# Transformer block with stick-breaking and top-k sparse attention plus squared-ReLU MLP

A Trainium2 kernel in raw Bass, and a series of changes to it. Each change is traced through the code, then its result is given.

The kernel gives each engine one instruction stream, and explicit semaphores order the streams against each other. The sync queue loads weight slabs into four `raw` slots. ScalarE and VectorE cut each slab into a float32r high part and a remainder, so that TensorE can multiply in three passes. Four of the five projection groups (KVI, QSB, KSB, QSA) have heads normalised and are turned by `turn` and `turned`; VSB is copied to `v_sb`. Between them, 24 index logits are scored into `topmask` and reduced by `topk_steps` to the mask for the sparse branch. The stick-breaking heads, the sparse heads, the gates, the output projection and a four-group feed-forward follow, with PSUM banks and SBUF buffers reused under counted waits.

## The inputs

The reference program's inputs, by name, type and shape:

~~~text
x: float32 [1, 512, 1024]
norm_mix: float32 [1, 1024]
w_in: float32 [1, 1024, 4648]
q_norm_sb: float32 [1, 64]
k_norm_sb: float32 [1, 64]
q_norm_sa: float32 [1, 64]
k_norm_sa: float32 [1, 64]
w_branch_sb: float32 [1, 512, 1024]
w_branch_sa: float32 [1, 512, 1024]
w_out: float32 [1, 1024, 1024]
norm_mlp: float32 [1, 1024]
w_ff1: float32 [1, 1024, 4096]
w_ff2: float32 [1, 4096, 1024]
~~~

## The kernel

This version passes the check below. Parts that the changes do not touch are left out, as marked.

~~~python
from contextlib import ExitStack
import concourse.bass as bass
from concourse import mybir
ALU = mybir.AluOpType
ACT = mybir.ActivationFunctionType
AX = mybir.AxisListType
F32 = mybir.dt.float32
F32R = mybir.dt.float32r
I32 = mybir.dt.int32
BF16 = mybir.dt.bfloat16
P = 128
S = 512
D = 1024
FF = 4 * D
TB = S // P
KD = D // P
HD = 64
SBH = 8
SAH, SAKV = 8, 2
GQ = SAH // SAKV
IXH, IXD = 8, 32
TOPK = min(256, S // 4)
EPS = 1e-6
MASKED = -1e30
TAKEN = -3e38
C_QSB, C_KSB, C_VSB, C_QSA, C_KVI = 0, 512, 1024, 1536, 2048
C_KW = 2560
C_GATE = 2600
RAW, CUT, SLAB = 4, 2, 2048
GROUPS = [C_KVI, C_QSB, C_KSB, C_QSA, C_VSB]
KVI, QSB, KSB, QSA, VSB = range(5)
SL_PROJ = 0
SL_GATE = SL_PROJ + 2 * len(GROUPS)
SL_BR = SL_GATE + 8
SL_OUT = SL_BR + 4
SL_FF = SL_OUT + 4
FG = 4
SL_END = SL_FF + 8 * FG
ZCOL = [0, 512, 1024, 896]
ZW = 1280
WARM = (8, 27)
def block_kernel(nc, x, norm_mix, w_in, q_norm_sb, k_norm_sb, q_norm_sa, k_norm_sa,
                 w_branch_sb, w_branch_sa, w_out, norm_mlp, w_ff1, w_ff2, out):
    ctx = ExitStack()
    with ctx:
        def sb(name, shape, dt, where=ctx):
            return where.enter_context(nc.sbuf_tensor(name, shape, dt))
        def sem(name):
            return ctx.enter_context(nc.semaphore(name))
# ... lines 50 to 103 left out
        def slot(j, n=1):
            return gates[:, j:j + n, :].rearrange("p a b -> p (a b)")
        x_tok = gates[:, 0:8, :].rearrange("p (m a) b -> p m (a b)", m=TB)
        xres = x_tok
        SQ = 8
        def rows_t(u):
            return slot((10 if u < 8 else 12) + u % 2)
# ... lines 111 to 122 left out
        MOFF = [0, 128, 384, 768]
# ... lines 124 to 129 left out
        ps = ctx.enter_context(nc.psum_tensor("ps", [P, 8 * S], F32))
        def bank(j, a=0, b=S):
            return ps[:, j * S + a:j * S + b]
# ... lines 133 to 160 left out
        def rows(w, r0, nk, c0, nc_):
            return w[r0:r0 + nk * P, c0:c0 + nc_].rearrange("(k p) c -> p k c", p=P)
        x_d = x[0]
        win, wsb, wsa, wout, wf1, wf2 = w_in[0], w_branch_sb[0], w_branch_sa[0], w_out[0], w_ff1[0], w_ff2[0]
        def slab_source(i):
# ... lines 166 to 184 left out
            return [(0, P, 4, rows(wf2, 1024 * g + half * 512, 4, n * 512, 512))]
        def slab_arrived(i):
            n = sum(len(slab_source(j)) for j in range(i % RAW, i + 1, RAW))
            return raw_in[i % RAW], 16 * n
        def slab_used(i):
            if i < SL_GATE:
                g, half = divmod(i - SL_PROJ, 2)
                return (proj_done, 4 * g + 4) if half or g == 0 else (half_done, g)
            if i < SL_BR:
                return gate_done, 2 * (i - SL_GATE) + 2
            if i < SL_OUT:
                return br_done, 4 * (i - SL_BR) + 4
            if i < SL_FF:
                n, half = divmod(i - SL_OUT, 2)
                return (wo_done, 4 * n + 4) if half or n == 1 else (half_done, len(GROUPS))
            g, j = divmod(i - SL_FF, 8)
            if j < 4:
                return f1_done, 8 * g + 2 * j + 2
            n, half = divmod(j - 4, 2)
            return (f2_done, 8 * g + 4 * n + 4) if half else (half_done, len(GROUPS) + 2 * g + n + 1)
        def cut_slot(i, part, k, nk):
            w = SLAB // nk
            slab = part[:, i % CUT, :]
            if i == SL_FF:
                slab = cut3_hi if part is cut_hi else cut3_lo
            return slab[:, k * w:(k + 1) * w]
        def act_cut(i, part=0, parts=1):
            if part == 0:
                nc.scalar.wait_ge(*slab_arrived(i))
                if i >= CUT and i != SL_FF:
                    nc.scalar.wait_ge(*slab_used(i - CUT))
            w = SLAB // parts
            cut = nc.scalar.activation(cut_slot(i, cut_hi, part, parts), raw[:, i % RAW, part * w:(part + 1) * w], ACT.Copy)
            if part == parts - 1:
                cut.then_inc(hi_done, 1)
        def dve_cut(i, part=0, parts=1):
            nc.vector.wait_ge(hi_done, i + 1)
            w = SLAB // parts
            cut = nc.vector.tensor_tensor(cut_slot(i, cut_lo, part, parts), raw[:, i % RAW, part * w:(part + 1) * w],
                                          cut_slot(i, cut_hi, part, parts).bitcast(F32), ALU.subtract)
            if part == parts - 1:
                cut.then_inc(lo_done, 1)
        def stationary_weights(i, k, nk, col, dst, rhs_hi, rhs_lo, start, stop):
            w_hi = cut_slot(i, cut_hi, k, nk)[:, col:col + P]
            w_lo = cut_slot(i, cut_lo, k, nk)[:, col:col + P]
            nc.tensor.matmul(dst, w_hi, rhs_hi, start=start, stop=False)
            nc.tensor.matmul(dst, w_hi, rhs_lo, start=False, stop=False)
            return nc.tensor.matmul(dst, w_lo, rhs_hi, start=False, stop=stop)
        def moving_weights(i, k, dst, l_hi, l_lo, start, stop):
            w_hi, w_lo = cut_slot(i, cut_hi, k, 4), cut_slot(i, cut_lo, k, 4)
            nc.tensor.matmul(dst, l_hi, w_hi, start=start, stop=False)
            nc.tensor.matmul(dst, l_hi, w_lo, start=False, stop=False)
            return nc.tensor.matmul(dst, l_lo, w_hi, start=False, stop=stop)
        def sa_head(n):
            r, g = divmod(n % 8, SAKV)
            return GQ * g + r
        block = ctx.enter_context(nc.Block())
        @block.sync
        def _(sp):
            def load(i):
                if i >= RAW:
                    sp.wait_ge(lo_done, i - RAW + 1)
                for p0, np_, nk, src in slab_source(i):
                    dst = raw[p0:p0 + np_, i % RAW, :].rearrange("p (k c) -> p k c", k=nk)
                    sp.dma_start(dst, src).then_inc(raw_in[i % RAW], 16)
            sp.dma_start(x_tok[:, 0, :], x_d[0:P, :]).then_inc(x_in[0], 16)
            sp.dma_start(gain_rows[0:8, :], norm_mix[0].rearrange("(a b) -> a b", b=P)).then_inc(gains_in, 16)
            sp.dma_start(gain_rows[8:16, :], norm_mlp[0].rearrange("(a b) -> a b", b=P)).then_inc(gains_in, 16)
            for j, g in enumerate((q_norm_sb, k_norm_sb, q_norm_sa, k_norm_sa)):
                sp.dma_start(gain_rows[16 + j:17 + j, :].rearrange("o (a b) -> o a b", b=HD),
                             g.unsqueeze(1).to_broadcast([1, 2, HD])).then_inc(gains_in, 16)
            load(0)
            sp.dma_start(x_tok[:, 1, :], x_d[P:2 * P, :]).then_inc(x_in[1], 16)
            load(1)
            for m in range(2, TB):
                sp.dma_start(x_tok[:, m, :], x_d[m * P:(m + 1) * P, :]).then_inc(x_in[m], 16)
            sp.dma_start(kw_raw, rows(win, 0, 8, C_KW, 40)).then_inc(kw_in, 16)
            for i in range(2, 6):
                load(i)
            sp.wait_ge(kix_out, 1)
            for quad in range(4):
                p = slice(IXD * quad, IXD * quad + IXD)
                sp.dma_start(k_in[p, :], k_parts[quad % 2][0:IXD, :].bitcast(F32)).then_inc(ix_stacked, 16)
            sp.wait_ge(tr_out, 4)
            for quad in range(4):
                p = slice(IXD * quad, IXD * quad + IXD)
                for h in range(4):
                    sp.dma_start(q_in[p, h::4, :],
                                 q_parts[quad // 2][IXD * h:IXD * h + IXD, :, :].bitcast(F32)).then_inc(ix_stacked, 16)
            for i in range(6, SL_OUT + 4):
                load(i)
            for m in range(TB):
                sp.wait_ge(mg_cut, 4 * (m // 2) + 4)
                sp.dma_start(xres[:, m, :], x_d[m * P:(m + 1) * P, :]).then_inc(x2_in[m], 16)
            for i in range(SL_OUT + 4, SL_END):
                load(i)
            for n in range(2):
                for m in range(TB):
                    sp.wait_ge(f2_out, 8 * (FG - 1) + 4 * n + m + 1)
                    sp.dma_start(out[0, m * P:(m + 1) * P, n * 512:(n + 1) * 512],
                                 xres[:, m, n * 512:(n + 1) * 512]).then_inc(y_out, 16)
            sp.wait_ge(y_out, 16 * 8)
        @block.gpsimd
        def _(pool):
            count = [0]
            def link(ins):
                count[0] += 1
                ins.then_inc(pool_self, 1)
                pool.wait_ge(pool_self, count[0])
# ... lines 294 to 304 left out
            def rows_rsqrt(m):
                pool.wait_ge(row_sq, m + 1)
                link(pool.tensor_scalar(row_ms[:, m:m + 1], row_ss[:, m:m + 1], 1.0 / D, EPS, ALU.mult, ALU.add))
                pool.tensor_tensor(row_r[:, m:m + 1], row_ms[:, m:m + 1], minus_half[:, 0:1],
                                   ALU.pow).then_inc(row_ready, 1)
# ... lines 310 to 312 left out
            for g in range(4):
                nh = 2 if g == KVI else 8
                for m in range(TB):
                    if g == KVI and m == 2:
                        pool.memset(kz_sa[:, :, :], 0.0).then_inc(q_zero, 1)
                    if g == KSB and m != 2:
                        b = (1, 2, None, 3)[m]
                        pool.wait_ge(score_done, 8 * b)
                        diag = topmask[b][:, b * P:(b + 1) * P]
                        pool.affine_select(out=diag, in_=diag, compare_op=ALU.is_ge, fill=MASKED, base=0,
# ... lines 323 to 338 left out
            for n in range(32):
# ... lines 340 to 343 left out
                if n % 8 == 0:
                    if b:
                        pool.wait_ge(mask_ready, b)
                    link(pool.tensor_scalar(bias, dist[:, (3 - b) * P:S], -0.5, None, ALU.mult))
                    pool.tensor_tensor(bias, bias, topmask[b], ALU.add).then_inc(bias_done, 1)
                else:
                    pool.wait_ge(bias_done, n)
                    pool.tensor_scalar(bias, sa_bias[(n - 1) % 4][:, 0:w], 2.0 ** (sa_head(n - 1) - sa_head(n)), None,
                                       ALU.mult).then_inc(bias_done, 1)
            for f in range(8):
                pool.wait_ge(br_out, 8 * (f // 4) + 4 + f % 4 + 1)
                pool.tensor_tensor(gates[:, f, :], gates[:, f, :], gates[:, 8 + f, :], ALU.add).then_inc(mg_sum, 1)
            for m in range(TB):
                rows_rsqrt(TB + m)
            for c in range(FF // P):
                pool.wait_ge(f1_hi, c + 1)
                pool.tensor_tensor(a_lo[:, c % KD, :], ff_sq[c % 2], a_hi[:, c % KD, :].bitcast(F32),
                                   ALU.subtract).then_inc(f1_cut, 1)
        @block.scalar
        def _(act):
            A = nc.scalar.activation
            def norm_square(m, src, junk):
                A(junk, src, ACT.Square, accum_out=row_ss[:, m:m + 1]).then_inc(row_sq, 1)
            def norm_hi(u, dst):
                m, hf = divmod(u % 8, 2)
                act.wait_ge(nt_gained, u + 1)
                A(dst[:, 4 * hf:4 * hf + 4, m * P:(m + 1) * P],
                  rows_t(u).rearrange("p (a b) -> p a b", a=4), ACT.Copy).then_inc(nt_hi, 1)
            nc.scalar.preload_act_table_set("natural_log_exp_and_others")
            for m in range(TB):
# ... lines 374 to 377 left out
                if m == 0:
                    act.wait_ge(gain_t, 1)
                    A(gain[:, :], bank(7, 0, 20), ACT.Copy).then_inc(gain_ready, 1)
                    norm_hi(0, a_hi)
                    norm_hi(1, a_hi)
# ... lines 383 to 390 left out
            for j in (16, 18):
                A(gain[:, j:j + 1], gain[:, j:j + 1], ACT.Copy, scale=HD ** -0.5).then_inc(gain_ready, 1)
            act.wait_ge(kw_in, 16)
            A(kw_hi, kw_raw, ACT.Copy).then_inc(kw_hi_done, 1)
            def square(n):
                g, m = divmod(n, TB)
                act.wait_ge(proj_done, n + 1)
                if n >= 1:
                    act.wait_ge(ss_done, n)
                w = P if g == KVI else S
                A(slot(2)[:, 0:w], bank(m, 0, w), ACT.Square).then_inc(sq_done, 1)
            def turned(n):
                g, m = divmod(n, TB)
                act.wait_ge(tr_done, n + 1)
                b, t = 4 + n % 2, slice(m * P, (m + 1) * P)
                if g == KVI:
                    for q in range(2):
                        p = slice(64 * q, 64 * q + 64)
                        A(kz_sa[p, q, t], bank(b, 0, P)[p, :], ACT.Copy, scale=gain[p, 19:20])
                    A(q_parts[0][:, :, t], bank(b, P, 3 * P).rearrange("p (a b) -> p a b", a=2),
                      ACT.Copy).then_inc(qix_hi, 1)
                elif g == QSB:
                    for q in range(2):
                        p = slice(64 * q, 64 * q + 64)
                        ins = A(qz_sb[p, q::2, t], bank(b)[p, :].rearrange("p (a b) -> p a b", a=4), ACT.Copy,
                                scale=gain[p, 16:17])
                    ins.then_inc(tr_out, 1)
                else:
                    dst, gj = {KSB: (kT_sb, 17), QSA: (qT_sa, 18)}[g]
                    A(dst[:, :, t], bank(b).rearrange("p (a b) -> p a b", a=4), ACT.Copy,
                      scale=gain[:, gj:gj + 1]).then_inc(tr_out, 1)
            def index_start():
                act.wait_ge(wT_done, 1)
                A(w_tok[:, :, :], bank(7, 0, TB * IXH).rearrange("p (a b) -> p a b", a=TB), ACT.Copy,
                  scale=IXH ** -0.5).then_inc(w_ready, 1)
                act.wait_ge(ix_stacked, 20 * 16)
                A(q_stack[:, 0:4, :], q_in[:, 0:4, :], ACT.Copy).then_inc(ix_ready, 1)
            def index_relus(part):
                for u in range(4 * part, 4 * part + 4):
                    w = (u // 8 + 2) * P
                    act.wait_ge(rel_done, u + 1)
                    if u >= 2:
                        act.wait_ge(score_done, u - 1)
                    A(rel[u % 2][:, 0:w], bank(6 + u % 2, 0, w), ACT.Relu, scale=IXD ** -0.5).then_inc(relu_done, 1)
            for g in range(5):
                if g == KVI:
                    for m in range(3):
                        square(m)
                else:
                    if g == QSB:
                        act.wait_ge(gain_ready, 3)
                        act.wait_ge(q_zero, 1)
                    if g == KSB:
                        act.wait_ge(q_zero, 2)
                    for m in range(TB):
                        if g == KSB and m == 2:
                            index_start()
                        if g == KSB and m >= 2:
                            index_relus(m - 2)
                        turned(4 * (g - 1) + m)
                act_cut(2 * g + 2)
                if g < 4:
                    for m in range(3 if g == KVI else 0, TB):
                        if g == KSB:
                            index_relus(2 + m)
                        square(4 * g + m)
                act_cut(2 * g + 3)
            def zset(h):
                return ps[:, 3 * (h % 2) * S:3 * (h % 2) * S + ZW]
            def log_part(h):
                act.wait_ge(z_done, h + 1)
                if h >= 2:
                    act.wait_ge(tri_done, h - 1)
                buf = lg[:, h % 2, :]
                A(buf, zset(h), ACT.Abs).then_inc(act_self, 1)
                act.wait_ge(act_self, 2 * h + 1)
                A(buf, buf, ACT.Exp, scale=-1.0).then_inc(act_self, 1)
                act.wait_ge(act_self, 2 * h + 2)
                A(buf, buf, ACT.Ln, bias=1.0).then_inc(ln_done, 1)
            def gate_out(f):
                act.wait_ge(gate_done, f + 1)
                A(gates[:, f, :], bank(7), ACT.Exp, scale=-1.0).then_inc(gate_exp, 1)
            glns = [0]
            def gate_sigmoid(f):
                act.wait_ge(gate_exp, f + 1)
                A(gates[:, f, :], gates[:, f, :], ACT.Ln, bias=1.0).then_inc(gate_ln, 1)
                glns[0] += 1
                act.wait_ge(gate_ln, glns[0])
                A(gates[:, f, :], gates[:, f, :], ACT.Exp, scale=-1.0).then_inc(gsb_ready if f < 8 else gsa_ready, 1)
            log_part(0)
            for h in range(SBH):
# ... lines 482 to 490 left out
            for n in range(32 + 2):
# ... lines 492 to 496 left out
                if n >= 2:
# ... lines 498 to 504 left out
                    A(pT[u % 2][:, q % 2, 0:b + 1, q % 4 // 2, :],
                      bank(2 + q % 2, 0, (b + 1) * P).rearrange("p (a b) -> p a b", b=P), ACT.Copy).then_inc(pt_out, 1)
                    if q % 4 == 3 and q < 31:
                        gate_out(8 + q // 4)
# ... lines 509 to 517 left out
            for c in range(8):
                if c == 4:
                    act.wait_ge(osa_out, 8)
                A(b_hi[:, c, :], (oT_sb if c < 4 else qT_sa)[:, c % 4, :], ACT.Copy).then_inc(o_hi, 1)
            gate_out(15)
            gate_sigmoid(15)
# ... lines 524 to 544 left out
            def ff1_hidden(c):
                act.wait_ge(f1_done, c + 1)
                A(ff_relu[c % 2], bank(6 + c % 2), ACT.Relu).then_inc(f1_relu, 1)
                act.wait_ge(f1_sq, c + 1)
                A(a_hi[:, c % KD, :], ff_sq[c % 2], ACT.Copy).then_inc(f1_hi, 1)
# ... lines 550 to 558 left out
        def _(dve):
            count = [0]
            def link(ins):
                count[0] += 1
                ins.then_inc(dve_self, 1)
                dve.wait_ge(dve_self, count[0])
            V = nc.vector
# ... lines 566 to 571 left out
            def norm_scale(m, dst, src):
                dve.wait_ge(row_ready, m + 1)
                V.tensor_scalar(dst, src, row_r[:, m:m + 1], None, ALU.mult).then_inc(row_scaled, 1)
            def norm_gain(u, g0):
                hf = u % 2
                dve.wait_ge(nt_done, u + 1)
                if u >= 2:
                    dve.wait_ge(nt_cut, u - 1)
                V.tensor_tensor(rows_t(u).rearrange("p (a b) -> p a b", a=4),
                                bank(4 + u % 2).rearrange("p (a b) -> p a b", a=4),
                                gain[:, g0 + 4 * hf:g0 + 4 * hf + 4].unsqueeze(2).to_broadcast([P, 4, P]),
                                ALU.mult).then_inc(nt_gained, 1)
            def norm_lo(u, hi, lo):
                m, hf = divmod(u % 8, 2)
                at = (slice(None), slice(4 * hf, 4 * hf + 4), slice(m * P, (m + 1) * P))
                dve.wait_ge(nt_hi, u + 1)
                V.tensor_tensor(lo[at], rows_t(u).rearrange("p (a b) -> p a b", a=4), hi[at].bitcast(F32),
                                ALU.subtract).then_inc(nt_cut, 1)
            def norm_block(m, g0, hi, lo):
                for u in (2 * m, 2 * m + 1):
                    norm_gain(u, g0)
                for u in (2 * m, 2 * m + 1):
                    norm_lo(u, hi, lo)
# ... lines 595 to 604 left out
            dve.wait_ge(kw_hi_done, 1)
            V.tensor_tensor(kw_lo, kw_raw, kw_hi.bitcast(F32), ALU.subtract).then_inc(kw_cut, 1)
            def topk_steps():
                for b in range(1, TB):
                    dve.wait_ge(causal_done, b)
                    for r in range(TOPK // 8):
                        link(V.max(best8[:, :], topmask[b]))
                        link(V.match_replace(out=topmask[b], in_to_replace=best8[:, :], in_values=topmask[b],
                                             imm_value=TAKEN))
                        yield
                    V.tensor_scalar(topmask[b], topmask[b], TAKEN * 0.5, MASKED, ALU.is_gt, ALU.mult).then_inc(mask_ready, 1)
                    yield
            steps = topk_steps()
            def topk(n):
                for _ in range(n):
                    next(steps, None)
            def head_sums(n):
                g, m = divmod(n, TB)
                nh = 2 if g == KVI else 8
                dve.wait_ge(sq_done, n + 1)
                if n >= 2:
                    dve.wait_ge(hr_done, n - 1)
                V.tensor_reduce(head_ss[:, n % 2, 0:nh], slot(2)[:, 0:nh * HD].rearrange("p (h d) -> p h d", d=HD),
                                AX.X, ALU.add).then_inc(ss_done, 1)
            def head_scaled(n):
                g, m = divmod(n, TB)
                nh = 2 if g == KVI else 8
                if n >= 2:
                    dve.wait_ge(tr_done, n - 1)
                dve.wait_ge(hr_done, n + 1)
                r = head_r[:, n % 2, 0:nh]
                if g == KVI:
                    V.tensor_copy(v_sa[:, m, :], bank(m, P, 2 * P))
                    V.tensor_copy(tok[n % 2][:, P:3 * P], bank(m, 2 * P, 4 * P))
                if g == QSA:
                    V.tensor_tensor(tok[n % 2].rearrange("p (r g d) -> p g r d", g=2, d=HD),
                                    bank(m).rearrange("p (g r d) -> p g r d", g=2, d=HD),
                                    r.rearrange("p (g r) -> p g r", g=2).unsqueeze(3).to_broadcast([P, 2, 4, HD]),
                                    ALU.mult).then_inc(proj_out, 1)
                else:
                    V.tensor_tensor(tok[n % 2][:, 0:nh * HD].rearrange("p (h d) -> p h d", d=HD),
                                    bank(m, 0, nh * HD).rearrange("p (h d) -> p h d", d=HD),
                                    r.unsqueeze(2).to_broadcast([P, nh, HD]), ALU.mult).then_inc(proj_out, 1)
            def index_scores(part):
                for u in range(4 * part, 4 * part + 4):
                    b, h = u // 8 + 1, u % 8
                    dve.wait_ge(relu_done, u + 1)
                    src, wgt = rel[u % 2][:, 0:(b + 1) * P], w_tok[:, b, h:h + 1]
                    if h == 0:
                        V.tensor_scalar(topmask[b], src, wgt, None, ALU.mult).then_inc(score_done, 1)
                    else:
                        dve.wait_ge(score_done, u)
                        V.scalar_tensor_tensor(out=topmask[b], in0=src, scalar=wgt, in1=topmask[b],
                                               op0=ALU.mult, op1=ALU.add).then_inc(score_done, 1)
            for g in range(5):
                if g == KVI:
                    head_sums(0)
                    head_scaled(0)
                    head_sums(1)
                    head_scaled(1)
                    head_sums(2)
                if g == QSB:
                    for m in range(TB):
                        dve.wait_ge(qix_hi, m + 1)
                        t = slice(m * P, (m + 1) * P)
                        V.tensor_tensor(q_parts[1][:, :, t], bank(4 + m % 2, P, 3 * P).rearrange("p (a b) -> p a b", a=2),
                                        q_parts[0][:, :, t].bitcast(F32), ALU.subtract).then_inc(tr_out, 1)
                if g == KSB:
                    dve.wait_ge(ix_stacked, 20 * 16)
                    V.tensor_copy(k_stack[:, :], k_in)
                    V.tensor_copy(q_stack[:, 4:8, :], q_in[:, 4:8, :]).then_inc(ix_ready, 1)
                    dve.wait_ge(w_ready, 1)
                    index_scores(0)
                    index_scores(1)
                dve_cut(2 * g + 2)
                if g < 4:
                    if g == KVI:
                        dve.wait_ge(kix_done, 1)
                        link(V.tensor_copy(k_parts[0][0:IXD, :], bank(6)[0:IXD, :]))
                        V.tensor_tensor(k_parts[1][0:IXD, :], bank(6)[0:IXD, :], k_parts[0][0:IXD, :].bitcast(F32),
                                        ALU.subtract)
                        V.tensor_copy(kw_sb[32:40, :], bank(6)[32:40, :]).then_inc(kix_out, 1)
                    if g == KSB:
                        for m in range(TB):
                            index_scores(2 + m)
                            if m < 3:
                                head_sums(4 * g + m)
                            if m in (1, 2):
                                head_scaled(4 * g + m - 1)
                    for m in range(2 if g in (KVI, KSB) else 0, TB):
                        if g in (QSB, QSA) or m == 3:
                            head_sums(4 * g + m)
                        if g >= KSB:
                            topk(1)
                        head_scaled(4 * g + m)
                else:
                    for m in range(TB):
                        dve.wait_ge(proj_done, 16 + m + 1)
                        V.tensor_copy(v_sb[:, m, :], bank(m)).then_inc(proj_out, 1)
                        topk(1)
# ... lines 705 to 707 left out
            def zset(h):
                return ps[:, 3 * (h % 2) * S:3 * (h % 2) * S + ZW]
            def softplus(h):
                buf = lg[:, h % 2, :]
                dve.wait_ge(ln_done, h + 1)
                link(V.scalar_tensor_tensor(out=buf, in0=zset(h), scalar=0.0, in1=buf, op0=ALU.max, op1=ALU.add))
                if h >= 1:
                    dve.wait_ge(tri_done, h)
                link(V.tensor_copy(sp_hi[:, :], buf))
                V.tensor_tensor(sp_lo[:, :], buf, sp_hi[:, :].bitcast(F32), ALU.subtract).then_inc(sp_done, 1)
            def sa_values_out(u):
                b, rp = divmod(u, 2)
                dve.wait_ge(pv_done, u + 1)
                V.tensor_copy(qT_sa[:, 2 * rp:2 * rp + 2, b * P:(b + 1) * P],
                              bank(4 + u % 2, 0, 2 * P).rearrange("p (a b) -> p a b", a=2)).then_inc(osa_out, 1)
            def sa_logits(n):
                w, j = (n // 8 + 1) * P, n % 4
                dve.wait_ge(s_done, n + 1)
                dve.wait_ge(bias_done, n + 1)
                dve.wait_ge(tri_done, 7 if n < 2 else 8)
                if n >= 4:
                    dve.wait_ge(pt_done, n - 3)
                V.tensor_tensor_reduce(out=sa_s[j][:, 0:w], in0=bank(n % 2, 0, w), in1=sa_bias[j][:, 0:w],
                                       scale=-1.0, scalar=3.0e38, op0=ALU.add, op1=ALU.min,
                                       accum_out=snmax[:, j:j + 1]).then_inc(smax_done, 1)
            def pair_out(c):
                dve.wait_ge(av_done, c + 1)
                V.tensor_copy(oT_sb[:, c, :], bank(6)).then_inc(osb_out, 1)
            for h in range(SBH):
                softplus(h)
                if h % 2 == 0 and h:
                    dve_cut(SL_GATE + 1 + h // 2)
                topk(2 if h == 0 else 3)
                if h % 2 == 0 and h:
                    pair_out(h // 2 - 1)
            sa_logits(0)
            sa_logits(1)
            for n in range(2, 32 + 2):
                if n == 4:
                    pair_out(3)
                if n < 32:
                    sa_logits(n)
                q = n - 2
                w, j = (q // 8 + 1) * P, q % 4
                dve.wait_ge(p_done, q + 1)
                link(V.reciprocal(rcp_l[:, j:j + 1], sum_p[:, j:j + 1]))
                V.tensor_scalar(sa_s[j][:, 0:w], sa_s[j][:, 0:w], rcp_l[:, j:j + 1], None, ALU.mult).then_inc(pn_done, 1)
                topk(0 if n < 8 else 1 if n < 20 else 60)
                if n % 8 in (5, 6) and n < 32:
                    dve_cut(SL_GATE + 5 + n // 8, n % 8 - 5, 2)
                if n >= 8 and n % 4 == 0:
                    sa_values_out(n // 4 - 2)
            sa_values_out(7)
            for c in range(8):
                dve.wait_ge(o_hi, c + 1)
                V.tensor_tensor(b_lo[:, c, :], (oT_sb if c < 4 else qT_sa)[:, c % 4, :],
                                b_hi[:, c, :].bitcast(F32), ALU.subtract).then_inc(o_cut, 1)
            dve_cut(SL_BR + 1)
            for q in range(4):
                dve_cut(SL_BR + 2 + q)
                dve.wait_ge(*((gsb_ready, 8) if q % 2 == 0 else (gsa_ready, 4 * (q // 2) + 4)))
                for j in range(4):
                    f = 8 * (q % 2) + 4 * (q // 2) + j
                    dve.wait_ge(br_done, 4 * q + j + 1)
                    V.tensor_tensor(gates[:, f, :], bank(4 * (q % 2) + j), gates[:, f, :], ALU.mult).then_inc(br_out, 1)
                if q % 2:
                    for j in range(4):
                        f = 4 * (q // 2) + j
                        dve.wait_ge(mg_hi, f + 1)
                        V.tensor_tensor(a_lo[:, f, :], gates[:, f, :], a_hi[:, f, :].bitcast(F32),
                                        ALU.subtract).then_inc(mg_cut, 1)
            def add_to_x(n, m):
                part = xres[:, m, n * 512:(n + 1) * 512]
                return V.tensor_tensor(part, bank(m), part, ALU.add)
# ... lines 782 to 796 left out
            def ff1_square(c):
                dve.wait_ge(f1_relu, c + 1)
                if c >= 2:
                    dve.wait_ge(f1_cut, c - 1)
                V.scalar_tensor_tensor(out=ff_sq[c % 2], in0=bank(6 + c % 2), scalar=0.0, in1=ff_relu[c % 2],
                                       op0=ALU.max, op1=ALU.mult).then_inc(f1_sq, 1)
            for g in range(FG):
                for j in range(8):
# ... lines 805 to 816 left out
        def _(pe):
            T = nc.tensor
            def norm_turn(m, src):
                pe.wait_ge(row_scaled, m + 1)
                for hf in range(2):
                    u = 2 * m + hf
                    if u >= 2:
                        pe.wait_ge(nt_gained, u - 1)
                    for k in range(4):
                        t = T.transpose(bank(4 + u % 2, k * P, (k + 1) * P),
                                        src[:, (4 * hf + k) * P:(4 * hf + k + 1) * P], ident[:, :])
                    t.then_inc(nt_done, 1)
            def keep_warm(n):
                for _ in range(n):
                    T.matmul(bank(6), ident_b, cold_b[:, :], start=True, stop=True)
# ... lines 832 to 834 left out
            pe.wait_ge(gains_in, 96)
            T.transpose(bank(7, 0, 20), gain_rows[:, :], ident[0:20, 0:20]).then_inc(gain_t, 1)
            def slab_ready(i):
                pe.wait_ge(lo_done, i + 1)
            def project_part(g, half, m, between=None):
                for k in range(4):
                    kk, t = 4 * half + k, slice(m * P, (m + 1) * P)
                    mm = moving_weights(SL_PROJ + 2 * g + half, k, bank(m), a_hi[:, kk, t], a_lo[:, kk, t],
                                        start=(kk == 0), stop=(kk == 7))
                    if between is not None:
                        between(k)
                return mm
            def project(g, half, index=False):
                slab_ready(SL_PROJ + 2 * g + half)
                for m in range(TB):
                    if half == 0:
                        pe.wait_ge(proj_out, 4 * (g - 1) + m + 1)
                    u0 = 4 * (4 * half + m - 2)
                    if index and u0 == 0:
                        pe.wait_ge(ix_ready, 2)
                        pe.wait_ge(w_ready, 1)
                    mm = project_part(g, half, m, (lambda k: index_logits(u0 + k)) if index and u0 >= 0 else None)
                    if half == 1:
                        mm.then_inc(proj_done, 1)
                    elif m == TB - 1:
                        mm.then_inc(half_done, 1)
                    if half == 0:
                        turn(4 * (g - 1) + m)
            def turn(n):
                g, m = divmod(n, TB)
                pe.wait_ge(proj_out, n + 1)
                if n >= 2:
                    pe.wait_ge(tr_out, n - 1)
                for k in range(3 if g == KVI else 4):
                    t = T.transpose(bank(4 + n % 2, k * P, (k + 1) * P), tok[n % 2][:, k * P:(k + 1) * P], ident[:, :])
                t.then_inc(tr_done, 1)
# ... lines 871 to 873 left out
            for m in range(TB):
# ... lines 875 to 880 left out
                if m == 1:
                    norm_turn(2, x_tok[:, 2, :])
                project_part(KVI, 1, m).then_inc(proj_done, 1)
                if m == 1:
                    norm_turn(3, x_tok[:, 3, :])
            pe.wait_ge(kw_cut, 1)
            for k in range(KD):
                T.matmul(bank(6)[0:40, :], kw_hi[:, k, :], a_hi[:, k, :], start=(k == 0), stop=False)
                T.matmul(bank(6)[0:40, :], kw_hi[:, k, :], a_lo[:, k, :], start=False, stop=False)
                mm = T.matmul(bank(6)[0:40, :], kw_lo[:, k, :], a_hi[:, k, :], start=False, stop=(k == KD - 1))
            mm.then_inc(kix_done, 1)
            def index_weights():
                pe.wait_ge(kix_out, 1)
                for m in range(TB):
                    t = T.transpose(bank(7, m * IXH, (m + 1) * IXH), kw_sb[32:40, m * P:(m + 1) * P], ident[32:40, 32:40])
                t.then_inc(wT_done, 1)
            def index_logits(u):
                b, h = u // 8 + 1, u % 8
                if u >= 2:
                    pe.wait_ge(relu_done, u - 1)
                T.matmul(bank(6 + u % 2, 0, (b + 1) * P), q_stack[:, h, b * P:(b + 1) * P],
                         k_stack[:, 0:(b + 1) * P], start=True, stop=True).then_inc(rel_done, 1)
            for g in range(1, 5):
                if g == KSB:
                    index_weights()
                project(g, 0, g == KSB)
                project(g, 1, g == KSB)
            def zt(h, i, t0=None):
                t0 = i if t0 is None else t0
                a = 3 * (h % 2) * S + ZCOL[i]
                return ps[:, a + (t0 - i) * P:a + (4 - i) * P]
            def logits(h):
                c = h // 2
                if h >= 2:
                    pe.wait_ge(a_done, h - 1)
                for i in range(4):
                    T.matmul(zt(h, i), kT_sb[:, c, i * P:(i + 1) * P], qz_sb[:, h, i * P:S],
                             start=(i != 3), stop=False, skip_group_check=True)
                    mm = T.matmul(zt(h, i)[:, 0:P], ident_b, mask_b, start=False, stop=False, skip_group_check=True)
                mm.then_inc(z_done, 1)
            def sum_later(h):
                pe.wait_ge(sp_done, h + 1)
                for i in range(4):
                    for j in range(i, 4):
# ... lines 925 to 929 left out
                        for part in (sp_hi, sp_lo):
                            mm = T.matmul(zt(h, i, j), tri_r if i == j else ones_r, part[:, a:a + (4 - j) * P],
                                          start=False, stop=False, skip_group_check=True)
                mm.then_inc(tri_done, 1)
            def weighted_values(c):
                pe.wait_ge(a_done, 2 * c + 2)
                if c >= 1:
                    pe.wait_ge(osb_out, c)
                for i in range(4):
                    for h in (2 * c, 2 * c + 1):
                        p0 = 64 * (h % 2)
                        mm = T.matmul(bank(6, i * P, S)[p0:p0 + 64, :], v_sb[:, i, h * HD:(h + 1) * HD],
                                      weights[h % 2][:, ZCOL[i]:ZCOL[i] + (4 - i) * P], start=(i == 0), stop=(i == 3),
                                      skip_group_check=True)
                mm.then_inc(av_done, 1)
            def gate(f, k0=0, k1=KD):
                i = SL_GATE + f // 2
                if k0 == 0:
                    slab_ready(i)
                    if f >= 1:
                        pe.wait_ge(gate_exp, f)
                for k in range(k0, k1):
                    mm = stationary_weights(i, k, KD, (f % 2) * P, bank(7), a_hi[:, k, :], a_lo[:, k, :],
                                            start=(k == 0), stop=(k == KD - 1))
                if k1 == KD:
                    mm.then_inc(gate_done, 1)
            def sa_scores(n):
                b = n // 8
                r, g = divmod(n % 8, SAKV)
                if n >= 2:
                    pe.wait_ge(smax_done, n - 1)
                T.matmul(bank(n % 2, 0, (b + 1) * P), qT_sa[:, r, b * P:(b + 1) * P],
                         kz_sa[:, g, 0:(b + 1) * P], start=True, stop=True).then_inc(s_done, 1)
            pe.wait_ge(const_cut, 1)
            pe.wait_ge(tr_out, 16)
            pe.wait_ge(proj_out, 19)
            pe.wait_ge(score_done, 24)
            logits(0)
            for h in range(SBH):
# ... lines 969 to 981 left out
            def sa_turn(n):
                b = n // 8
                pe.wait_ge(pn_done, n + 1)
                if n >= 2:
                    pe.wait_ge(pt_out, n - 1)
                for i in range(b + 1):
                    t = T.transpose(bank(2 + n % 2, i * P, (i + 1) * P), sa_s[n % 4][:, i * P:(i + 1) * P], ident[:, :])
                t.then_inc(pt_done, 1)
            def sa_values(u):
                b = u // 2
                pe.wait_ge(pt_out, 4 * u + 4)
                if u >= 2:
                    pe.wait_ge(osa_out, u - 1)
                for i in range(b + 1):
                    for g in range(SAKV):
                        mm = T.matmul(bank(4 + u % 2, 0, 2 * P)[64 * g:64 * g + 64, :], v_sa[:, i, 64 * g:64 * g + 64],
                                      pT[u % 2][:, g, i], start=(i == 0), stop=(i == b))
                mm.then_inc(pv_done, 1)
# ... lines 1000 to 1028 left out
            def out_part(n, half, m):
                for k in range(4):
                    kk, t = 4 * half + k, slice(m * P, (m + 1) * P)
                    if n == 0 and m == 0:
                        pe.wait_ge(mg_cut, kk + 1)
                    mm = moving_weights(SL_OUT + 2 * n + half, k, bank(m), a_hi[:, kk, t], a_lo[:, kk, t],
                                        start=(kk == 0), stop=(kk == 7))
                return mm
# ... lines 1037 to 1055 left out
            def ff1_part(c, t0, t1):
                for k in range(KD):
                    mm = stationary_weights(SL_FF + 8 * (c // 8) + c % 8 // 2, k, KD, (c % 2) * P,
                                            bank(6 + c % 2, t0, t1), b_hi[:, k, t0:t1], b_lo[:, k, t0:t1],
                                            start=(k == 0), stop=(k == KD - 1))
                return mm
# ... lines 1062 to 1097 left out
_INS = ["x", "norm_mix", "w_in", "q_norm_sb", "k_norm_sb", "q_norm_sa", "k_norm_sa",
        "w_branch_sb", "w_branch_sa", "w_out", "norm_mlp", "w_ff1", "w_ff2"]
_OUTS = [((1, S, D), "float32")]
def kernel(**inputs):
# ... lines 1102 to 1107 left out
    for name in _INS:
        a = _np.ascontiguousarray(inputs[name])
        arrays[f"in_{name}_dram"] = a
        args.append(nc.dram_tensor(f"in_{name}_dram", a.shape, _mybir.dt.from_np(a.dtype), kind="ExternalInput").ap())
    for i, (shape, dtype) in enumerate(_OUTS):
        dt = _mybir.dt.from_np(_np.dtype(dtype))
        args.append(nc.dram_tensor(f"out_{i}_dram", shape, dt, kind="ExternalOutput").ap())
# ... lines 1115 to 1119 left out
~~~

## The check

Each version is built for the chip and then run in the instruction-level simulator with its race detector on. The run must end, and the outputs must be finite and agree with the reference within bounds. A version can fail by a data race (a PSUM bank conflict among them), a semaphore race, a deadlock, NaN or inf, wrong values, a read of memory that it has not written, or a refusal by the build. The simulator fills memory that was never written with NaN and refuses most reads of bytes that still belong to an earlier tile.

## Change 1, to the kernel above

~~~diff
--- before.py
+++ after.py
@@ -419,14 +419,8 @@
                     dst, gj = {KSB: (kT_sb, 17), QSA: (qT_sa, 18)}[g]
                     A(dst[:, :, t], bank(b).rearrange("p (a b) -> p a b", a=4), ACT.Copy,
                       scale=gain[:, gj:gj + 1]).then_inc(tr_out, 1)
-            def index_start():
-                act.wait_ge(wT_done, 1)
-                A(w_tok[:, :, :], bank(7, 0, TB * IXH).rearrange("p (a b) -> p a b", a=TB), ACT.Copy,
-                  scale=IXH ** -0.5).then_inc(w_ready, 1)
-                act.wait_ge(ix_stacked, 20 * 16)
-                A(q_stack[:, 0:4, :], q_in[:, 0:4, :], ACT.Copy).then_inc(ix_ready, 1)
             def index_relus(part):
-                for u in range(4 * part, 4 * part + 4):
+                for u in range(3 * part, 3 * part + 3):
                     w = (u // 8 + 2) * P
                     act.wait_ge(rel_done, u + 1)
                     if u >= 2:
@@ -442,17 +436,20 @@
                         act.wait_ge(q_zero, 1)
                     if g == KSB:
                         act.wait_ge(q_zero, 2)
+                        act.wait_ge(wT_done, 1)
+                        A(w_tok[:, :, :], bank(7, 0, TB * IXH).rearrange("p (a b) -> p a b", a=TB), ACT.Copy,
+                          scale=IXH ** -0.5).then_inc(w_ready, 1)
+                        act.wait_ge(ix_stacked, 20 * 16)
+                        A(q_stack[:, 0:4, :], q_in[:, 0:4, :], ACT.Copy).then_inc(ix_ready, 1)
                     for m in range(TB):
-                        if g == KSB and m == 2:
-                            index_start()
-                        if g == KSB and m >= 2:
-                            index_relus(m - 2)
+                        if g == KSB:
+                            index_relus(m)
                         turned(4 * (g - 1) + m)
                 act_cut(2 * g + 2)
                 if g < 4:
                     for m in range(3 if g == KVI else 0, TB):
                         if g == KSB:
-                            index_relus(2 + m)
+                            index_relus(TB + m)
                         square(4 * g + m)
                 act_cut(2 * g + 3)
             def zset(h):
@@ -646,7 +643,7 @@
                                     bank(m, 0, nh * HD).rearrange("p (h d) -> p h d", d=HD),
                                     r.unsqueeze(2).to_broadcast([P, nh, HD]), ALU.mult).then_inc(proj_out, 1)
             def index_scores(part):
-                for u in range(4 * part, 4 * part + 4):
+                for u in range(3 * part, 3 * part + 3):
                     b, h = u // 8 + 1, u % 8
                     dve.wait_ge(relu_done, u + 1)
                     src, wgt = rel[u % 2][:, 0:(b + 1) * P], w_tok[:, b, h:h + 1]
@@ -674,8 +671,8 @@
                     V.tensor_copy(k_stack[:, :], k_in)
                     V.tensor_copy(q_stack[:, 4:8, :], q_in[:, 4:8, :]).then_inc(ix_ready, 1)
                     dve.wait_ge(w_ready, 1)
-                    index_scores(0)
-                    index_scores(1)
+                    for part in range(4):
+                        index_scores(part)
                 dve_cut(2 * g + 2)
                 if g < 4:
                     if g == KVI:
@@ -685,12 +682,12 @@
                                         ALU.subtract)
                         V.tensor_copy(kw_sb[32:40, :], bank(6)[32:40, :]).then_inc(kix_out, 1)
                     if g == KSB:
-                        for m in range(TB):
-                            index_scores(2 + m)
-                            if m < 3:
-                                head_sums(4 * g + m)
-                            if m in (1, 2):
-                                head_scaled(4 * g + m - 1)
+                        for part in range(4, 8):
+                            index_scores(part)
+                            if part < 7:
+                                head_sums(4 * g + part - 4)
+                            if part in (5, 6):
+                                head_scaled(4 * g + part - 5)
                     for m in range(2 if g in (KVI, KSB) else 0, TB):
                         if g in (QSB, QSA) or m == 3:
                             head_sums(4 * g + m)
@@ -841,19 +838,15 @@
                     kk, t = 4 * half + k, slice(m * P, (m + 1) * P)
                     mm = moving_weights(SL_PROJ + 2 * g + half, k, bank(m), a_hi[:, kk, t], a_lo[:, kk, t],
                                         start=(kk == 0), stop=(kk == 7))
-                    if between is not None:
+                    if between is not None and k < 3:
                         between(k)
                 return mm
-            def project(g, half, index=False):
+            def project(g, half, between=None):
                 slab_ready(SL_PROJ + 2 * g + half)
                 for m in range(TB):
                     if half == 0:
                         pe.wait_ge(proj_out, 4 * (g - 1) + m + 1)
-                    u0 = 4 * (4 * half + m - 2)
-                    if index and u0 == 0:
-                        pe.wait_ge(ix_ready, 2)
-                        pe.wait_ge(w_ready, 1)
-                    mm = project_part(g, half, m, (lambda k: index_logits(u0 + k)) if index and u0 >= 0 else None)
+                    mm = project_part(g, half, m, between and (lambda k: between(12 * half + 3 * m + k)))
                     if half == 1:
                         mm.then_inc(proj_done, 1)
                     elif m == TB - 1:
@@ -894,6 +887,9 @@
                 for m in range(TB):
                     t = T.transpose(bank(7, m * IXH, (m + 1) * IXH), kw_sb[32:40, m * P:(m + 1) * P], ident[32:40, 32:40])
                 t.then_inc(wT_done, 1)
+                pe.wait_ge(tr_out, 4)
+                pe.wait_ge(ix_ready, 2)
+                pe.wait_ge(w_ready, 1)
             def index_logits(u):
                 b, h = u // 8 + 1, u % 8
                 if u >= 2:
@@ -903,8 +899,8 @@
             for g in range(1, 5):
                 if g == KSB:
                     index_weights()
-                project(g, 0, g == KSB)
-                project(g, 1, g == KSB)
+                project(g, 0, index_logits if g == KSB else None)
+                project(g, 1, index_logits if g == KSB else None)
             def zt(h, i, t0=None):
                 t0 = i if t0 is None else t0
                 a = 3 * (h % 2) * S + ZCOL[i]
~~~

The 24 index logits, relus and scores are spread three per token block over both halves of the KSB projection, and their waits move ahead of it. Two things are to be checked: whether numbering and order of `rel_done`, `relu_done` and `score_done` agree across engines, and whether `ix_ready` and `w_ready` reach the counts `index_weights` awaits without needing any later `turn`.

The logits are numbered `12 * half + 3 * m + k` with k below 3, so TensorE raises `rel_done` for u = 0 to 23 in order. ScalarE runs `index_relus` and VectorE runs `index_scores` for parts 0 to 7, three each. `relu_done` and `score_done` therefore count the same u, and the numbering agrees.

`index_weights` now holds `pe.wait_ge(ix_ready, 2)`, ahead of KSB's `project`. One increment is ScalarE's copy. The other is VectorE's copy of `q_in[:, 4:8, :]`, in its `g == KSB` pass. Before that, VectorE must finish its QSB pass, `head_scaled(4)` to `head_scaled(7)`. `head_scaled(6)` waits for `tr_done` at n - 1 = 5. TensorE made turns 0 to 3 in the first half of QSB, so `tr_done` is 4. `turn(4)` lies in the first half of KSB, behind the `ix_ready` wait.

TensorE thus holds at `ix_ready` 1 of 2 for VectorE, and VectorE holds at `tr_done` 4 of 5 for TensorE. Neither moves again.

Verdict: it deadlocks.

Result: the version deadlocked.

~~~text
DeadlockException: Deadlock detected!
simulate(): machine quiescent with 12 timeline(s) still parked — deadlock:
  Core 0: DVE waits for PE, PE waits for DVE.
  Core 0: DVE is stuck at I-1550 (EventSemaphore, just before kernel.py:642): tr_done (Sem140) is 4 and must be >= 5. PE I-3017 (Matmult, kernel.py:862) would add 1, but comes 21 instructions after I-2994, where PE is stuck; 11 more instructions would add to it.
  Core 0: PE is stuck at I-2994 (EventSemaphore, just before kernel.py:235): ix_ready (Sem154) is 1 and must be >= 2. DVE I-1562 (TensorCopy, kernel.py:672) would add 1, but comes 8 instructions after I-1550, where DVE is stuck.
[cut]
~~~

## Change 2, to the kernel above

~~~diff
--- before.py
+++ after.py
@@ -663,36 +663,32 @@
                     head_sums(1)
                     head_scaled(1)
                     head_sums(2)
+                if g != QSB:
+                    dve_cut(2 * g + 2)
                 if g == QSB:
-                    for m in range(TB):
-                        dve.wait_ge(qix_hi, m + 1)
-                        t = slice(m * P, (m + 1) * P)
-                        V.tensor_tensor(q_parts[1][:, :, t], bank(4 + m % 2, P, 3 * P).rearrange("p (a b) -> p a b", a=2),
-                                        q_parts[0][:, :, t].bitcast(F32), ALU.subtract).then_inc(tr_out, 1)
-                if g == KSB:
-                    dve.wait_ge(ix_stacked, 20 * 16)
-                    V.tensor_copy(k_stack[:, :], k_in)
-                    V.tensor_copy(q_stack[:, 4:8, :], q_in[:, 4:8, :]).then_inc(ix_ready, 1)
                     dve.wait_ge(w_ready, 1)
-                    index_scores(0)
-                    index_scores(1)
-                dve_cut(2 * g + 2)
+                    for u in range(24):
+                        b, h = u // 8 + 1, u % 8
+                        dve.wait_ge(relu_done, u + 1)
+                        src, wgt = rel[u % 2][:, 0:(b + 1) * P], w_tok[:, b, h:h + 1]
+                        if h == 0:
+                            V.tensor_scalar(topmask[b], src, wgt, None, ALU.mult).then_inc(score_done, 1)
+                        else:
+                            dve.wait_ge(score_done, u)
+                            V.scalar_tensor_tensor(out=topmask[b], in0=src, scalar=wgt, in1=topmask[b],
+                                                   op0=ALU.mult, op1=ALU.add).then_inc(score_done, 1)
+                        if u == 1:
+                            dve_cut(2 * g + 2)
+                        if u % 6 == 5 and u < 18:
+                            head_sums(4 * g + u // 6)
+                        if u in (9, 15):
+                            head_scaled(4 * g + u // 6 - 1)
                 if g < 4:
                     if g == KVI:
                         dve.wait_ge(kix_done, 1)
-                        link(V.tensor_copy(k_parts[0][0:IXD, :], bank(6)[0:IXD, :]))
-                        V.tensor_tensor(k_parts[1][0:IXD, :], bank(6)[0:IXD, :], k_parts[0][0:IXD, :].bitcast(F32),
-                                        ALU.subtract)
-                        V.tensor_copy(kw_sb[32:40, :], bank(6)[32:40, :]).then_inc(kix_out, 1)
-                    if g == KSB:
-                        for m in range(TB):
-                            index_scores(2 + m)
-                            if m < 3:
-                                head_sums(4 * g + m)
-                            if m in (1, 2):
-                                head_scaled(4 * g + m - 1)
-                    for m in range(2 if g in (KVI, KSB) else 0, TB):
-                        if g in (QSB, QSA) or m == 3:
+                        V.tensor_copy(kw_sb[0:40, :], bank(6)[0:40, :]).then_inc(kix_out, 1)
+                    for m in range(2 if g in (KVI, QSB) else 0, TB):
+                        if g > QSB or m == 3:
                             head_sums(4 * g + m)
                         if g >= KSB:
                             topk(1)
~~~

On the vector engine, index scoring moves from KSB to QSB, the preparation of `q_parts[1]`, `k_parts`, `k_stack` and half of `q_stack` is removed, and `kw_sb` receives forty rows. Two things are to be checked: whether every buffer and semaphore count that other engines still consume has a producer, and whether `w_ready` can be reached before the vector engine's QSB `head_scaled` calls.

`pe.wait_ge(tr_out, 16)` counts the four removed subtractions into `q_parts[1]` and ScalarE's twelve `turned` calls for QSB, KSB and QSA; KVI's `turned` raises only `qix_hi`. In QSB's first half TensorE makes `turn(0)` and `turn(1)`, then `turn(2)` waits for `tr_out` at 1. The count is 0, and the next producer, `turned(4)`, needs `tr_done` 5. TensorE stops with `tr_done` at 2.

`w_ready` comes from `index_start`, which awaits `wT_done`, raised in `index_weights` after QSB's `project`. VectorE, past its KVI `head_scaled` calls, stands at `dve.wait_ge(w_ready, 1)`. Supplying `tr_out` would still leave a circle: `index_start` follows `turned(4)`, which needs `turn(4)`, which needs `proj_out` 5 from `head_scaled(4)`, behind that same wait.

`ix_ready` also keeps one producer against a wait for 2, which TensorE meets only after `turn(2)`. `k_parts` loses its writes, so the `k_in` transfers carry no index keys, but the copy that used `k_in` is gone. The queues stop first.

Verdict: it deadlocks.

Result: the version deadlocked.

~~~text
DeadlockException: Deadlock detected!
simulate(): machine quiescent with 52 timeline(s) still parked — deadlock:
  core 0 I-1522: parked on SemWait { wait: SyncWait { sync_type: semaphore, id: 146, ant_name: Some("w_ready"), wait_mode: sem_ge_imm, wait_value: Some(1), wait_reg: None }, receive_overhead_ns: 11 }
  core 0 I-275: parked on SemWait { wait: SyncWait { sync_type: semaphore, id: 137, ant_name: Some("ss_done"), wait_mode: sem_ge_imm, wait_value: Some(5), wait_reg: None }, receive_overhead_ns: 35 }
  core 0 I-277: parked on DeviceAcquire { device: Engine { engine: Pool, component: WAIT_STAGE }, role: OTHER, parts: DeviceParts { mask: 65535, mode: 0 } }
  core 0 I-279: parked on DeviceAcquire { device: Engine { engine: Pool, component: WAIT_STAGE }, role: OTHER, parts: DeviceParts { mask: 65535, mode: 0 } }
[cut]
~~~

## Change 3, to the kernel above

~~~diff
--- before.py
+++ after.py
@@ -740,6 +740,7 @@
                 topk(2 if h == 0 else 3)
                 if h % 2 == 0 and h:
                     pair_out(h // 2 - 1)
+            topk(60)
             sa_logits(0)
             sa_logits(1)
             for n in range(2, 32 + 2):
@@ -752,7 +753,6 @@
                 dve.wait_ge(p_done, q + 1)
                 link(V.reciprocal(rcp_l[:, j:j + 1], sum_p[:, j:j + 1]))
                 V.tensor_scalar(sa_s[j][:, 0:w], sa_s[j][:, 0:w], rcp_l[:, j:j + 1], None, ALU.mult).then_inc(pn_done, 1)
-                topk(0 if n < 8 else 1 if n < 20 else 60)
                 if n % 8 in (5, 6) and n < 32:
                     dve_cut(SL_GATE + 5 + n // 8, n % 8 - 5, 2)
                 if n >= 8 and n % 4 == 0:
~~~

The remaining `topk` steps, formerly interleaved with the sparse-attention loop on the vector engine, all run before `sa_logits(0)`. Two things are to be checked: whether each `causal_done` count that `topk_steps` awaits is reached without any later vector-engine instruction, and whether `topk(60)` exhausts the steps, so that `mask_ready` reaches every count the GPSIMD engine awaits.

GPSIMD makes the causal `affine_select` on `topmask[b]` in its KSB passes, after `pool.wait_ge(score_done, 8 * b)`, at 8, 16 and 24. VectorE issues all 24 scores in its own KSB pass, through `index_scores(0)` to `index_scores(5)`, four each. `topk(60)` stands behind the whole `for g in range(5)` loop and the eight `softplus` calls, so the scores and every `head_sums` precede it. GPSIMD's `for g in range(4)` loop also precedes its `for n in range(32)` loop, where `mask_ready` is awaited. The selections therefore need nothing from behind `topk(60)`.

`TOPK` is min(256, 128) = 128, so a block takes 16 rounds and one mask step: 17, and 51 for three blocks. Printed calls before the moved one make 2 in KSB, 4 in QSA, 4 in VSB and 2 + 7 × 3 = 23 beside `softplus`, 33 in all. At most eighteen remain; 60 covers them, and `next(steps, None)` is harmless after the end. Each block raises `mask_ready` once, reaching 3, the highest b. The steps wait only for `causal_done` and their own `link` counts, so delaying `sa_logits(0)` closes no circle.

Verdict: it passes the check.

Result: the version passed the check.
